# A change to a kernel

A Trainium2 kernel in Tile. Each change is traced through the code before it is run; then its result is given, and at the end why.

## The inputs

From the reference program:

~~~python
D_MODEL = 1024
BATCH = 1
SEQ = 256
DEPTH = 2
N_MIXERS = 4
HEAD_DIM = 64
Q_BLOCK = 128
D_FF = 2816
EPS = 1e-6
NEG = -1e30
FORCE = 1e9
NSA_HQ = 16
NSA_HKV = 4
CMP_BLOCK = 32
CMP_STRIDE = 16
CMP_HIDDEN = 256
SEL_BLOCK = 64
SEL_TOPK = 16
NSA_WINDOW = 512
NSA_IN = NSA_HQ * HEAD_DIM + 6 * NSA_HKV * HEAD_DIM + 3 * NSA_HQ
DIFF_H = 8
DIFF_IN = 3 * DIFF_H * 2 * HEAD_DIM
GDN_H = 8
GDN_DK = 128
GDN_DV = 128
GDN_CONV = 4
GDN_CHUNK = 64
GDN_QKV = GDN_H * (2 * GDN_DK + GDN_DV)
GDN_IN = GDN_QKV + 2 * GDN_H + GDN_H * GDN_DV
SWA_HQ = 16
SWA_HKV = 4
SWA_WINDOW = 128
SWA_IN = (SWA_HQ + 2 * SWA_HKV) * HEAD_DIM
kernel_name = "hybrid_nsa_diff_gdn_swa_macaron"
f32 = jnp.float32
~~~

The reference program's inputs, by name, type and shape:

~~~text
x: float32 [1, 256, 1024]
ffn1_norm: float32 [2, 1024]
ffn1_w_in: float32 [2, 1024, 5632]
ffn1_w_out: float32 [2, 2816, 1024]
mix_norm: float32 [2, 1024]
ffn2_norm: float32 [2, 1024]
ffn2_w_in: float32 [2, 1024, 5632]
ffn2_w_out: float32 [2, 2816, 1024]
nsa_w_in: float32 [1, 1024, 2608]
nsa_w_out: float32 [1, 1024, 1024]
nsa_q_norm: float32 [1, 64]
nsa_k_norm: float32 [1, 3, 64]
nsa_cmp_pos: float32 [1, 2, 32, 64]
nsa_cmp_w1: float32 [1, 2, 2048, 256]
nsa_cmp_w2: float32 [1, 2, 256, 64]
diff_w_in: float32 [1, 1024, 3072]
diff_w_out: float32 [1, 1024, 1024]
diff_q_norm: float32 [1, 64]
diff_k_norm: float32 [1, 64]
diff_lambda: float32 [1, 4, 64]
diff_subln: float32 [1, 128]
gdn_w_in: float32 [0, 1024, 4112]
gdn_w_out: float32 [0, 1024, 1024]
gdn_conv_w: float32 [0, 4, 3072]
gdn_a_log: float32 [0, 8]
gdn_dt_bias: float32 [0, 8]
gdn_o_norm: float32 [0, 128]
swa_w_in: float32 [0, 1024, 1536]
swa_w_out: float32 [0, 1024, 1024]
swa_q_norm: float32 [0, 64]
swa_k_norm: float32 [0, 64]
swa_sinks: float32 [0, 16]
~~~

## The kernel

This version passes the check below. Parts that the changes do not touch are left out, as marked.

~~~python
import math
from contextlib import ExitStack
import numpy as np
import concourse.bass as bass
import concourse.tile as tile
from concourse import mybir
from concourse._compat import with_exitstack
F32 = mybir.dt.float32
F32R = mybir.dt.float32r
I32 = mybir.dt.int32
AF = mybir.ActivationFunctionType
ALU = mybir.AluOpType
AX = mybir.AxisListType
P = 128
D = 1024
S = 256
KT = D // P
FF = 2816
NPAIR = FF // 256
EPS = 1e-6
DH = 64
HQ = 16
# ... lines 23 to 29 stand in the diff
C_R = 896
C_HM = 1152
C_RV = 1160
C_ONE = 1162
C_W = 1164
def _shape_constants():
# ... lines 36 to 40 left out
    slopes = 2.0 ** (-8.0 * np.arange(1, HQ + 1) / HQ)
    n = np.arange(NCMP)
    for tb in range(2):
# ... lines 44 to 55 left out
    return c
class Stream:
    def __init__(self, nc, wp, rb, sb):
        self.nc, self.wp, self.chunks = nc, wp, []
# ... lines 60 to 100 stand in the diff
                 nsa_w_in, nsa_w_out, nsa_q_norm, nsa_k_norm, nsa_cmp_pos, nsa_cmp_w1, nsa_cmp_w2,
                 diff_w_in, diff_w_out, diff_q_norm, diff_k_norm, diff_lambda, diff_subln, consts, out):
    nc = tc.nc
    pool = lambda name, bufs, **kw: ctx.enter_context(tc.tile_pool(name=name, bufs=bufs, **kw))
    cp = pool("cp", 1)
    xp = pool("xp", 1)
    wp = {k: pool("w" + k, 3) for k in ("raw", "hi", "lo")}
    wk = pool("wk", 2)
    bp = pool("bp", 1)
# ... lines 110 to 117 stand in the diff
        return f"{s}_{uid[0]}"
    def t8(name, dt=F32):
        return bp.tile([P, 2048], dt, tag="t8", bufs=5, name=nm(name))
    def t2(name, w=512, dt=F32):
        return wk.tile([P, 512], dt, tag="t2", bufs=8, name=nm(name))[:, :w]
    def t3(name, w=768):
        return wk.tile([P, 768], F32, tag="t3", bufs=3, name=nm(name))[:, :w]
    def tiny(name, w):
        return tp.tile([P, 32], F32, tag="tiny", bufs=24, name=nm(name))[:, :w]
    def halves(ap, n):
        return ap.rearrange("p (a b) -> p a b", a=n)
    x_nat = t8("xnat").rearrange("p (b d) -> p b d", b=2)
    xsrc = x[0].rearrange("(b p) d -> p b d", p=P)
    cst = cp.tile([P, C_W], F32, name="cst")
    rows_a = cp.tile([48, P], F32, name="rows_a")
    rows_b = cp.tile([40, P], F32, name="rows_b")
    gcol = cp.tile([P, 96], F32, name="gcol")
    w2sb = cp.tile([P, 2, 2, DH], F32, name="w2sb")
    lam = cp.tile([P, 256], F32, name="lam")
# ... lines 137 to 140 left out
    ident = cst[:, C_ID:C_ID + P]
    dp = cst[:, C_DP:C_DP + 256]
    biasc = cst[:, C_BC:C_BC + 512].rearrange("p (b h n) -> p b h n", b=2, n=NCMP)
    hmask = cst[:, C_HM:C_HM + 8]
# ... lines 145 to 151 stand in the diff
            o = 0
            for c0, wd in ranges:
# ... lines 154 to 160 stand in the diff
            for c in range(2):
# ... lines 162 to 168 stand in the diff
                src_cols("in", w_in, k0, 4, [(256 * p, 256), (FF + 256 * p, 256)])
            if p:
                src_cols("out", w_out, 2 * (p - 1), 2, [(0, D)])
        src_cols("out", w_out, 2 * (NPAIR - 1), 2, [(0, D)])
    def plan_proj(key, w, ranges, split):
        k0 = 0
        for nk in split:
            src_cols(key, w, k0, nk, ranges)
            k0 += nk
    def plan_op(w, order):
        for half, hg in order:
            src_cols("op%d%d" % (half, hg), w, 4 * hg, 4, [(512 * half, 512)])
    plan_ffn(ffn1_w_in[0], ffn1_w_out[0])
    wi = nsa_w_in[0]
    plan_proj("kc", wi, [(1024, 512)], (4, 4))
# ... lines 184 to 193 stand in the diff
    for key, c0 in (("dk0", 1024), ("dq0", 0), ("dv0", 2048), ("dk1", 1536), ("dq1", 512), ("dv1", 2560)):
# ... lines 195 to 225 stand in the diff
    posT = gcol[:, 56:88].rearrange("p (v i) -> p v i", v=2)
    def make_lambda():
        lpr = t2("lpr", 128)
        for c in range(2):
            nc.vector.tensor_tensor(lpr[:, c * DH:(c + 1) * DH], lam[:, 2 * c * DH:(2 * c + 1) * DH],
                                    lam[:, (2 * c + 1) * DH:(2 * c + 2) * DH], op=ALU.mult)
        lsum = tiny("lsum", 2)
        nc.vector.tensor_reduce(lsum, halves(lpr, 2), axis=AX.X, op=ALU.add)
        lexp = tiny("lexp", 2)
        nc.scalar.activation(lexp, lsum, AF.Exp)
        nc.vector.scalar_tensor_tensor(nlam, lexp[:, 1:2], -lam_init, lexp[:, 0:1], op0=ALU.add, op1=ALU.subtract)
    def rsqrt(v, n, out=None, np_=P):
        h, y, a = tiny("rh", n)[:np_], out if out is not None else tiny("ry", n)[:np_], tiny("ra", n)[:np_]
        nc.vector.tensor_scalar(h, v, -0.5, None, op0=ALU.mult)
        nc.vector.tensor_scalar(a.bitcast(I32), v.bitcast(I32), 1, None, op0=ALU.logical_shift_right)
        nc.vector.tensor_scalar(y.bitcast(I32), a.bitcast(I32), -1, 0x5F3759DF, op0=ALU.mult, op1=ALU.add)
        for _ in range(3):
# ... lines 243 to 246 left out
    class Norm:
        def __init__(self, g0):
            self.g0 = g0
            self.hi = xp.tile([P, KT, S], F32R, tag="xhi", name=nm("xhi"))
            self.lo = xp.tile([P, KT, S], F32R, tag="xlo", name=nm("xlo"))
# ... lines 252 to 265 left out
        def rms(self, ps):
            for tb in range(2):
                for c in range(2):
                    nc.tensor.matmul(ps[:, 2 * tb:2 * tb + 2], self.acc[:, c * S + tb * P:c * S + (tb + 1) * P], ones,
                                     start=(tb == 0 and c == 0), stop=c == 1, skip_group_check=True)
            v = tiny("v", 2)
            nc.vector.tensor_scalar(v, halves(ps[:, 0:4], 2)[:, :, 0], 1.0 / D, EPS, op0=ALU.mult, op1=ALU.add)
            self.r = xp.tile([P, 2], F32, tag="rcol", bufs=2, name=nm("rcol"))
            rsqrt(v, 2, self.r)
        def bcast(self, pb):
            for tb in range(2):
                nc.tensor.matmul(pb[:, tb * P:(tb + 1) * P], self.r[:, tb:tb + 1].to_broadcast([P, P]), ident,
                                 start=tb == 0, stop=True, skip_group_check=True)
            self.rb = xp.tile([P, S], F32, tag="rb", bufs=1, name=nm("rb"))
            nc.vector.tensor_copy(self.rb, pb[:, :S])
    def mm3(ps, wh, wl, xh, xl, start, stop):
        nc.tensor.matmul(ps, wh, xh, start=start, stop=False, skip_group_check=True)
        nc.tensor.matmul(ps, wh, xl, start=False, stop=False, skip_group_check=True)
        nc.tensor.matmul(ps, wl, xh, start=False, stop=stop, skip_group_check=True)
    def residual_bank(b, scale, nxt):
        xb = xT[:, 2 * b:2 * b + 2, :].rearrange("p k t -> p (k t)")
        nc.vector.scalar_tensor_tensor(xb, B[b], scale, xb, op0=ALU.mult, op1=ALU.add)
        nxt.bank(b)
    def ffn(nrm, nxt_g, last=False, first=False):
        hbuf = {}
        xn = None
        def stage1(p):
            gs = [B[4 + 2 * (p % 2)], B[5 + 2 * (p % 2)]]
            for half in range(2):
                hi, lo = W.next("in")
                hv = hi.rearrange("p (k c f) -> p k c f", k=4, c=2)
                lv = lo.rearrange("p (k c f) -> p k c f", k=4, c=2)
                for kk in range(4):
                    k = half * 4 + kk
                    for j in range(2):
# ... lines 301 to 310 stand in the diff
            sh = [t2("sh"), t2("sh")]
            for j in range(2):
                nc.vector.tensor_tensor(halves(ab[j], 2), halves(gs[j], 2), nrm.rb[:, None, :].to_broadcast([P, 2, S]), op=ALU.mult)
            for j in range(2):
# ... lines 315 to 317 left out
            for j in range(2):
                nc.scalar.copy(hh[:, j, :], sh[j][:, S:])
            for j in range(2):
                nc.vector.tensor_tensor(hl[:, j, :], sh[j][:, S:], hh[:, j, :].bitcast(F32), op=ALU.subtract)
            hbuf[p] = (hh, hl)
        def stage2(p, nxt=None):
            hh, hl = hbuf.pop(p)
            hi, lo = W.next("out")
            hv = hi.rearrange("p (j d) -> p j d", j=2)
            lv = lo.rearrange("p (j d) -> p j d", j=2)
            end = p == NPAIR - 1
            if last:
                for tb in range(2):
                    for ch in range(2):
                        yb = B[2 * tb + ch]
                        for j in range(2):
                            mm3(yb, hh[:, j, tb * P:(tb + 1) * P], hl[:, j, tb * P:(tb + 1) * P],
                                hv[:, j, ch * 512:(ch + 1) * 512], lv[:, j, ch * 512:(ch + 1) * 512],
                                p == 0 and j == 0, end and j == 1)
                        if end:
                            yo = t2("yo")
                            nc.vector.scalar_tensor_tensor(yo, yb, 0.5, xn[:, tb, ch * 512:(ch + 1) * 512],
                                                           op0=ALU.mult, op1=ALU.add)
                            nc.sync.dma_start(out[0, tb * P:(tb + 1) * P, ch * 512:(ch + 1) * 512], yo)
                return
            for d in range(KT):
                for j in range(2):
                    mm3(B[d // 2][:, (d % 2) * S:(d % 2 + 1) * S], hv[:, j, d * P:(d + 1) * P], lv[:, j, d * P:(d + 1) * P],
                        hh[:, j, :], hl[:, j, :], p == 0 and j == 0 and d % 2 == 0, end and j == 1)
                if end and d % 2:
# ... lines 348 to 358 stand in the diff
            if p == 0 and first:
# ... lines 360 to 367 stand in the diff
        nxt = Norm(nxt_g)
        stage2(NPAIR - 1, nxt)
        return nxt
    def proj(key, nrm, segs, split):
        tot = sum(sg[1] for sg in segs[0])
        k = 0
        for nk in split:
            hi, lo = W.next(key)
            hv = hi[:, :nk * tot].rearrange("p (k f) -> p k f", k=nk)
            lv = lo[:, :nk * tot].rearrange("p (k f) -> p k f", k=nk)
            for kk in range(nk):
                for tb in range(2):
                    o = 0
                    for ps, w, opens in segs[tb]:
                        mm3(ps, nrm.hi[:, k, tb * P:(tb + 1) * P], nrm.lo[:, k, tb * P:(tb + 1) * P],
                            hv[:, kk, o:o + w], lv[:, kk, o:o + w], k == 0 and opens, k == KT - 1)
                        o += w
                yield k
                k += 1
    def full(b):
        return [[(B[b], 512, True)], [(B[b + 1], 512, True)]]
    def qk_norm(b, nrm, r2, outs):
        ss = tiny("ss", 16)
        for tb in range(2):
# ... lines 392 to 395 left out
        for tb in range(2):
# ... lines 397 to 399 left out
        for tb in range(2):
# ... lines 401 to 405 left out
        nc.vector.tensor_tensor(r2, nrm.r, nrm.r, op=ALU.mult)
        nc.vector.tensor_scalar(r2, r2, 1.0 / DH, None, op0=ALU.mult)
        return r2
    def bias_tile(slope):
        b = wk.tile([P, 256], F32, tag="bias", bufs=3, name=nm("bias"))
        nc.gpsimd.tensor_scalar(b, dp, slope, None, op0=ALU.mult)
        return b
    def score_exp(ps, bias, p, mn, sm):
        nc.vector.tensor_tensor_reduce(p, ps, bias, 1.0, 3e38, op0=ALU.add, op1=ALU.min, accum_out=mn)
        nc.scalar.activation(p, p, AF.Exp, bias=mn, scale=-1.0, accum_out=sm)
    def out_proj(half, hg, oh, ol, nxt, scale):
        hi, lo = W.next("op%d%d" % (half, hg))
# ... lines 418 to 427 left out
        for _ in gen:
            pass
    class Fill:
        def __init__(self, gen):
            self.gen, self.live = gen, True
        def __call__(self, n=1):
            while self.live and n > 0:
                try:
                    next(self.gen)
# ... lines 437 to 439 left out
    def head_loop(n, qk, chain, tr, pv, fill, counts, mid=None):
        qk(0)
        chain(0)
        if mid:
            mid(0)
        for i in range(n):
            tr(i)
# ... lines 447 to 460 stand in the diff
        kcn = t8("kcn").rearrange("p (b h c d) -> p b h c d", b=2, h=8, c=2)
# ... lines 462 to 480 stand in the diff
        kn = [t2("kn"), t2("kn")]
        qk_norm(6, nrm, r2, kn)
        kd = t8("kd").rearrange("p (b h c d) -> p b h c d", b=2, h=8, c=2)
        for tb in range(2):
            nc.scalar.copy(kd[:, tb], halves(kn[tb], 8).unsqueeze(2).to_broadcast([P, 8, 2, DH]))
        kTh = t8("kTh", F32R).rearrange("p (h c s) -> p h c s", h=HKV, c=2)
        kTl = t8("kTl", F32R).rearrange("p (h c s) -> p h c s", h=HKV, c=2)
        def k_t(br, tb):
            pt = B[2 + tb]
            for h in range(HKV):
                nc.tensor.transpose(pt[:, h * P:(h + 1) * P], kd[:, tb, br * HKV + h].rearrange("p c d -> p (c d)"), ident)
            dst = kTh[:, :, br, tb * P:(tb + 1) * P]
            nc.scalar.activation(dst, halves(pt, HKV), AF.Copy, scale=gk[:, 1 + br:2 + br])
            nc.vector.scalar_tensor_tensor(kTl[:, :, br, tb * P:(tb + 1) * P], halves(pt, HKV), gk[:, 1 + br:2 + br],
                                           dst.bitcast(F32), op0=ALU.mult, op1=ALU.subtract)
        for k in proj("q0", nrm, full(0), (4, 4)):
            if k >= 4:
                k_t((k - 4) // 2, k % 2)
        def q_norm(b, dst):
            qn = [t2("qn"), t2("qn")]
            qk_norm(b, nrm, r2, qn)
            qhl = dst.rearrange("p (b h c d) -> p b h c d", b=2, h=8, c=2)
            for tb in range(2):
                t = qhl[:, tb]
                nc.scalar.copy(t[:, :, 0, :], halves(qn[tb], 8))
                nc.vector.tensor_tensor(t[:, :, 1, :], halves(qn[tb], 8), t[:, :, 0, :].bitcast(F32), op=ALU.subtract)
            return qhl
        qT = bp.tile([P, HQ, S], F32R, tag="qT", bufs=1, name=nm("qT"))
        def q_t(qhl, g, tb, hh, pt):
            for h in range(4):
                nc.tensor.transpose(pt[:, h * P:(h + 1) * P],
                                    qhl[:, tb, hh * 4 + h].rearrange("p c d -> p (c d)").bitcast(F32), ident)
            h0 = g * 8 + hh * 4
# ... lines 514 to 533 stand in the diff
        vb = []
        o = t8("o").rearrange("p (b f) -> p b f", b=2)
        oh = t8("oh", F32R).rearrange("p (k t) -> p k t", k=KT)
        ol = t8("ol", F32R).rearrange("p (k t) -> p k t", k=KT)
        oc_ = []
        def gates():
            nc.vector.tensor_scalar(gate, gate, 1.0, None, op0=ALU.add)
            nc.vector.reciprocal(gate, gate)
            for tb in range(2):
                nc.vector.tensor_scalar(fcg[:, tb, :], gv[:, tb, :, 0], rowv[:, tb:tb + 1], None, op0=ALU.mult)
        def mlp():
            for kv in range(2):
                for half in range(2):
                    raw, _ = W.next("w1")
                    wv = halves(raw, 8)
# ... lines 549 to 560 stand in the diff
            nc.vector.tensor_tensor(hg, hg, hx, op=ALU.mult)
            nc.scalar.activation(hg, hg, AF.Tanh)
# ... lines 563 to 569 stand in the diff
                                     w2sb[:, kv, c, :], start=c == 0, stop=c == 1, skip_group_check=True)
            cc, ck = t2("cc", 192), t2("ck", 128)
            nc.vector.tensor_copy(cc[:DH, :P], pc[:DH])
            css = tiny("css", 1)[:DH]
            nc.scalar.activation(cc[:DH, P:], cc[:DH, :DH], AF.Square, accum_out=css)
            cv = tiny("cv", 1)[:DH]
            nc.vector.tensor_scalar(cv, css, 1.0 / DH, EPS, op0=ALU.mult, op1=ALU.add)
            cr = rsqrt(cv, 1, np_=DH)
            for c in range(2):
                nc.vector.tensor_scalar(ck[:DH, c * DH:(c + 1) * DH], cc[:DH, :DH], cr[:, 0:1], None, op0=ALU.mult)
            yield
            pk = B[2]
            nc.tensor.transpose(pk[:, :DH], ck[:DH], ident[:DH, :DH])
            for g in range(2):
                nc.tensor.matmul(pk[:, (1 + g) * DH:(2 + g) * DH], cst[:DH, C_R + g * P:C_R + (g + 1) * P], cc[:DH, DH:P],
                                 start=True, stop=True, skip_group_check=True)
            kv_ = halves(pk[:, :DH], HKV)
# ... lines 587 to 589 left out
            vt_ = bp.tile([P, 2, 8, DH], F32, tag="kc2", bufs=2, name=nm("vb"))
# ... lines 591 to 595 left out
        def cmp_group(g):
            pes, fs = [], []
            for tb in range(2):
                ps = B[tb]
                for h in range(8):
                    nc.tensor.matmul(ps[:, h * 32:(h + 1) * 32], qT[:, 8 * g + h, tb * P:(tb + 1) * P],
                                     kcT[:, 2 * g + h // 4].rearrange("p c n -> p (c n)"), start=True, stop=True, skip_group_check=True)
            yield
            for tb in range(2):
                pv_ = B[tb][:, :256].rearrange("p (h c n) -> p h c n", h=8, c=2)
                sc = t2("csc", 128)
                sv = halves(sc, 8)
                nc.vector.tensor_tensor(sv, pv_[:, :, 0, :], biasc[:, tb, 8 * g:8 * g + 8, :], op=ALU.add)
                nc.vector.tensor_tensor(sv, pv_[:, :, 1, :], sv, op=ALU.add)
                mn = tiny("cmn", 8)
                nc.vector.tensor_reduce(mn, sv, axis=AX.X, op=ALU.min)
                nc.vector.tensor_tensor(sv, mn.unsqueeze(2).to_broadcast([P, 8, NCMP]), sv, op=ALU.subtract)
                pe = t2("cpe", 128)
                nc.scalar.activation(pe, sc, AF.Exp)
                sm = tiny("csm", 8)
                nc.vector.tensor_reduce(sm, halves(pe, 8), axis=AX.X, op=ALU.add)
                f = tiny("cf", 8)
                nc.vector.reciprocal(f, sm)
                nc.vector.tensor_tensor(f, f, fcg[:, tb, 8 * g:8 * g + 8], op=ALU.mult)
                pes.append(pe)
                fs.append(f)
                yield
            for tb in range(2):
                nc.tensor.transpose(B[tb][:, 256:384], pes[tb], ident)
                pcT = t2("pcT", 128)
                nc.scalar.copy(pcT, B[tb][:, 256:384])
                pes[tb] = pcT
            yield
            for tb in range(2):
                nc.tensor.matmul(B[tb], pes[tb], vb[g].rearrange("p h d -> p (h d)"), start=True, stop=True)
# ... lines 631 to 673 stand in the diff
            mn, sm = tiny("mn", 4), tiny("sm", 4)
            d["sm"] = sm
            for br in range(2):
                sl = slice(br * P, (br + 1) * P)
                score_exp(B[4][:, sl], d["bias"][:, P:], p[:, sl], mn[:, br:br + 1], sm[:, br:br + 1])
            for br in range(2):
                sl = slice(256 + br * 256, 512 + br * 256)
                score_exp(B[5][:, br * 256:(br + 1) * 256], d["bias"], p[:, sl], mn[:, 2 + br:3 + br], sm[:, 2 + br:3 + br])
        def tr(i):
            p = st[i]["p"]
            a, b = B[6], B[(7, 3)[i % 2]]
            for c in range(4):
                nc.tensor.transpose(a[:, c * P:(c + 1) * P], p[:, 256 + c * P:256 + (c + 1) * P], ident)
            for c in range(2):
                nc.tensor.transpose(b[:, c * P:(c + 1) * P], p[:, c * P:(c + 1) * P], ident)
            pT = st[i]["pT"] = t3("pT")
            nc.scalar.copy(pT[:, 256:], a)
            nc.vector.tensor_copy(pT[:, :256], b[:, :256])
        def pv(i):
            d = st.pop(i)
# ... lines 694 to 696 left out
            for br in range(2):
                v0 = br * 256 + kvh * DH
                nc.tensor.matmul(b[:, br * DH:(br + 1) * DH], pT[:, br * P:(br + 1) * P], vn[:, 0, v0:v0 + DH], start=True, stop=True,
                                 skip_group_check=True)
                for sb in range(2):
                    c = 256 + br * 256 + sb * P
                    nc.tensor.matmul(b[:, P + br * DH:P + (br + 1) * DH], pT[:, c:c + P], vn[:, sb, v0:v0 + DH],
                                     start=sb == 0, stop=sb == 1, skip_group_check=True)
            f = tiny("f", 4)
            nc.vector.reciprocal(f, sm)
            nc.vector.tensor_tensor(halves(f, 2), halves(f, 2), gv[:, :, i, 1:3], op=ALU.mult)
            tmp = t2("ot", 256)
            nc.vector.tensor_tensor(halves(tmp, 4), halves(b, 4), f.unsqueeze(2).to_broadcast([P, 4, DH]), op=ALU.mult)
# ... lines 710 to 721 stand in the diff
        run(out_proj(1, 1, oh, ol, nxt, 1.0))
        return nxt
    def diff(nrm, nxt_g):
# ... lines 725 to 729 left out
        def k_t(n, g, tb, pt):
            for c in range(4):
                nc.tensor.transpose(pt[:, c * P:(c + 1) * P], n[tb][:, c * P:(c + 1) * P], ident)
            nc.scalar.activation(kT[:, g * 4:g * 4 + 4, tb * P:(tb + 1) * P], halves(pt, 4), AF.Copy, scale=gk[:, 3:4])
        def q_t(n, g, tb, pt):
            for c in range(4):
                nc.tensor.transpose(pt[:, c * P:(c + 1) * P], n[tb][:, c * P:(c + 1) * P], ident)
            nc.scalar.copy(qT[:, g * 4:g * 4 + 4, tb * P:(tb + 1) * P], halves(pt, 4))
        def v_ev(g, b):
            for tb in range(2):
                nc.scalar.activation(vt[:, tb, g * 512:(g + 1) * 512], B[b + tb], AF.Copy, scale=nrm.r[:, tb:tb + 1])
        def normed(b, name):
            n = [t2(name), t2(name)]
# ... lines 743 to 750 stand in the diff
        for k in proj("dq0", nrm, full(6), (4, 4)):
            if k >= 6:
                k_t(kn, 0, k - 6, B[2 + k - 6])
        qn = normed(6, "qn")
        for k in proj("dv0", nrm, full(0), (4, 4)):
            if k >= 6:
                q_t(qn, 0, k - 6, B[2 + k - 6])
        v_ev(0, 0)
        ob = {}
        def sub_a(j):
            b = B[7]
            raw = ob[j] = t2("oraw")
            nc.vector.tensor_copy(raw, b)
        def sub_b(j, pt):
            raw = ob.pop(j)
            sq = t2("dsq")
            nc.scalar.activation(sq, raw, AF.Square)
# ... lines 768 to 777 left out
            dst = oh[:, 2 * j:2 * j + 2, :].rearrange("p h t -> p (h t)")
# ... lines 779 to 781 left out
            yield
        def filler():
            for _ in proj("dk1", nrm, full(2), (4, 4)):
                yield
            kn = normed(2, "kn")
            for k in proj("dq1", nrm, full(0), (4, 4)):
                if k >= 6:
                    k_t(kn, 1, k - 6, B[2 + k - 6])
                yield
            qn = normed(0, "qn")
            for k in proj("dv1", nrm, full(2), (4, 4)):
                if k >= 6:
                    q_t(qn, 1, k - 6, B[k - 6])
                yield
            v_ev(1, 2)
            yield from sub_b(0, B[0])
            yield from sub_b(1, B[1])
# ... lines 799 to 806 stand in the diff
                nc.tensor.matmul(B[4 + c][:, P:P + S], qT[pr, h, P:S], kT[pr, h, :], start=True, stop=True, skip_group_check=True)
            st[h] = dict(bias=bias)
        def chain(h):
            d = st[h]
            p = d["p"] = t3("p")
            mn, sm = tiny("mn", 4), tiny("sm", 4)
            d["sm"] = sm
            for c in range(2):
                sl = slice(c * P, (c + 1) * P)
                score_exp(B[4 + c][:, :P], d["bias"][:, P:], p[:, sl], mn[:, c:c + 1], sm[:, c:c + 1])
                sl = slice(256 + c * 256, 512 + c * 256)
                score_exp(B[4 + c][:, P:P + S], d["bias"], p[:, sl], mn[:, 2 + c:3 + c], sm[:, 2 + c:3 + c])
        def mid(h):
            d = st[h]
            p = d["p"]
            f = tiny("f", 4)
# ... lines 823 to 825 left out
            for tb in range(2):
                o0, w = (0, P) if tb == 0 else (256, S)
                nc.vector.tensor_scalar(p[:, o0 + w:o0 + 2 * w], p[:, o0 + w:o0 + 2 * w], f[:, 2 * tb + 1:2 * tb + 2], None,
                                        op0=ALU.mult)
                nc.vector.scalar_tensor_tensor(p[:, o0:o0 + w], p[:, o0:o0 + w], f[:, 2 * tb:2 * tb + 1],
                                               p[:, o0 + w:o0 + 2 * w], op0=ALU.mult, op1=ALU.add)
        def tr(h):
            p = st[h]["p"]
            for i, c in enumerate((0, 256, 256 + P)):
                nc.tensor.transpose(B[6][:, i * P:(i + 1) * P], p[:, c:c + P], ident)
            aT = st[h]["aT"] = t2("aT", 384)
            nc.scalar.copy(aT, B[6][:, :384])
        def pv(h):
            aT = st.pop(h)["aT"]
            vs = slice(h * P, (h + 1) * P)
            a = (h % 2) * 256
            nc.tensor.matmul(B[7][:, a:a + P], aT[:, :P], vt[:, 0, vs], start=True, stop=True, skip_group_check=True)
            for sb in range(2):
                nc.tensor.matmul(B[7][:, a + P:a + 2 * P], aT[:, (1 + sb) * P:(2 + sb) * P], vt[:, sb, vs],
                                 start=sb == 0, stop=sb == 1, skip_group_check=True)
# ... lines 846 to 852 stand in the diff
        nxt = Norm(nxt_g)
# ... lines 854 to 860 stand in the diff
    for b in range(4):
        for kk in range(2):
            for tb in range(2):
                nc.tensor.transpose(B[b][:, kk * S + tb * P:kk * S + (tb + 1) * P],
# ... lines 865 to 872 stand in the diff
    nrm = ffn(nrm, 24)
    nrm = diff(nrm, 40)
    ffn(nrm, None, last=True)
_INS = ["x", "ffn1_norm", "ffn1_w_in", "ffn1_w_out", "mix_norm", "ffn2_norm", "ffn2_w_in", "ffn2_w_out",
        "nsa_w_in", "nsa_w_out", "nsa_q_norm", "nsa_k_norm", "nsa_cmp_pos", "nsa_cmp_w1", "nsa_cmp_w2",
        "diff_w_in", "diff_w_out", "diff_q_norm", "diff_k_norm", "diff_lambda", "diff_subln"]
_OUTS = [((1, S, D), "float32")]
def kernel(**inputs):
    import concourse.bacc as _bacc
    from concourse.bass_utils import run_bass_kernel_spmd as _run
    nc = _bacc.Bacc("TRN2", target_bir_lowering=False, num_devices=1)
    arrays, args = {}, []
    data = {name: np.ascontiguousarray(inputs[name]) for name in _INS}
    data["consts"] = _shape_constants()
    for name, a in data.items():
        arrays[f"in_{name}_dram"] = a
        args.append(nc.dram_tensor(f"in_{name}_dram", a.shape, mybir.dt.from_np(a.dtype), kind="ExternalInput").ap())
    for i, (shape, dtype) in enumerate(_OUTS):
        args.append(nc.dram_tensor(f"out_{i}_dram", shape, mybir.dt.from_np(np.dtype(dtype)), kind="ExternalOutput").ap())
# ... lines 892 to 895 left out
~~~

## The check

Each version is built for the chip and then run in the instruction-level simulator with its race detector on. The run must end, and the outputs must be finite and agree with the reference within bounds. A version can fail by a data race, a semaphore race, a deadlock, NaN or inf, wrong values, a read of memory that it has not written, or a refusal by the build. The simulator fills memory that was never written with NaN and refuses most reads of bytes that still belong to an earlier tile. Tile gives a tile its slot at its first write; tiles of one tag take their slots in the order in which the code first writes them, while other ready work may be reordered; a deadlock over slots is found when the kernel is built.

## Change 1, to the kernel above

~~~diff
--- before.py
+++ after.py
@@ -23,7 +23,6 @@
 HKV = 4
 NCMP = 16
 BIG = 1e35
-MANUAL = True
 C_ID = 0
 C_DP = 128
 C_BC = 384
@@ -60,41 +59,55 @@
         self.rb, self.ahead = rb, sb - 1
         self.raw, self.split = {}, {}
         self.nl = self.ns = self.i = 0
+        self.done = 0
+        self.eager = True
+        self.pool = 0
     def _load(self):
         i = self.nl
         raw = self.wp["raw"].tile([P, 2048], F32, tag="raw", name=f"raw{i}")
         self.chunks[i][2](raw)
         self.raw[i] = raw
         self.nl += 1
-    def _split(self):
+    def _piece(self, step):
         i = self.ns
-        _, w, _, pieces = self.chunks[i]
-        raw = self.raw.pop(i)
-        if pieces:
-            hi = self.wp["hi"].tile([P, 2048], F32R, tag="hi", name=f"whi{i}")
-            lo = self.wp["lo"].tile([P, 2048], F32R, tag="lo", name=f"wlo{i}")
-            step = w // pieces
-            for c in range(0, w, step):
-                sl = slice(c, c + step)
-                self.nc.scalar.copy(hi[:, sl], raw[:, sl])
-                self.nc.vector.tensor_tensor(lo[:, sl], raw[:, sl], hi[:, sl].bitcast(F32), op=ALU.subtract)
-            self.split[i] = (hi, lo)
+        _, w, _, split = self.chunks[i]
+        raw = self.raw[i]
+        if split:
+            if self.done == 0:
+                self.split[i] = (self.wp["hi"].tile([P, 2048], F32R, tag="hi", name=f"whi{i}"),
+                                 self.wp["lo"].tile([P, 2048], F32R, tag="lo", name=f"wlo{i}"))
+            hi, lo = self.split[i]
+            a, b = self.done, min(w, self.done + step)
+            self.nc.scalar.copy(hi[:, a:b], raw[:, a:b])
+            m = b - int((b - a) * self.pool) // 64 * 64
+            self.nc.vector.tensor_tensor(lo[:, a:m], raw[:, a:m], hi[:, a:m].bitcast(F32), op=ALU.subtract)
+            if m < b:
+                self.nc.gpsimd.tensor_tensor(lo[:, m:b], raw[:, m:b], hi[:, m:b].bitcast(F32), op=ALU.subtract)
+            self.done = b
         else:
             self.split[i] = (raw, None)
-        self.ns += 1
-    def prefetch(self):
-        n = len(self.chunks)
-        while True:
-            while self.nl < min(n, self.ns + self.rb):
-                self._load()
-            if self.ns >= min(n, self.i + self.ahead):
-                return
-            self._split()
+            self.done = w
+        if self.done == w:
+            self.raw.pop(i)
+            self.ns += 1
+            self.done = 0
+        self.loads()
+    def loads(self):
+        while self.nl < min(len(self.chunks), self.ns + self.rb):
+            self._load()
+    def pump(self, n=1, step=2048):
+        self.loads()
+        while n > 0 and self.ns < min(len(self.chunks), self.i + self.ahead):
+            self._piece(step)
+            n -= 1
     def next(self, key):
         i = self.i
         assert self.chunks[i][0] == key, (self.chunks[i][0], key)
+        while self.ns <= i:
+            self._piece(2048)
         self.i += 1
-        self.prefetch()
+        if self.eager:
+            self.pump(99)
         return self.split.pop(i)
 @with_exitstack
 def trunk_kernel(ctx, tc, x, ffn1_norm, ffn1_w_in, ffn1_w_out, mix_norm, ffn2_norm, ffn2_w_in, ffn2_w_out,
@@ -110,8 +123,7 @@
     tp = pool("tp", 2)
     pp = pool("pp", 1, space=bass.MemoryType.PSUM)
     B = [pp.tile([P, 512], F32, name=f"bank{i}") for i in range(8)]
-    if MANUAL:
-        ctx.enter_context(tc.manual_schedule())
+    ctx.enter_context(tc.manual_schedule())
     uid = [0]
     def nm(s):
         uid[0] += 1
@@ -145,7 +157,7 @@
     rowv = cst[:, C_RV:C_RV + 2]
     ones = cp.tile([P, 2], F32, name="ones")
     W = Stream(nc, wp, 3, 3)
-    def src_cols(key, w, k0, nk, ranges, pieces=1):
+    def src_cols(key, w, k0, nk, ranges):
         tot = sum(r[1] for r in ranges)
         def fn(raw):
             v = raw[:, :nk * tot].rearrange("p (k f) -> p k f", k=nk)
@@ -154,7 +166,7 @@
                 nc.sync.dma_start(v[:, :, o:o + wd],
                                   w[k0 * P:(k0 + nk) * P, c0:c0 + wd].rearrange("(k p) f -> p k f", p=P))
                 o += wd
-        W.chunks.append((key, nk * tot, fn, pieces))
+        W.chunks.append((key, nk * tot, fn, True))
     def src_w1(kv, i0):
         def fn(raw):
             v = raw.rearrange("p (i f) -> p i f", i=8)
@@ -162,7 +174,7 @@
                 r0 = (16 * c + i0) * DH
                 nc.sync.dma_start(v[c * DH:(c + 1) * DH],
                                   nsa_cmp_w1[0, kv, r0:r0 + 8 * DH, :].rearrange("(i d) f -> d i f", d=DH))
-        W.chunks.append(("w1", 2048, fn, 0))
+        W.chunks.append(("w1", 2048, fn, False))
     def plan_ffn(w_in, w_out):
         for p in range(NPAIR):
             for k0 in (0, 4):
@@ -184,10 +196,10 @@
     plan_proj("k", wi, [(1536, 256), (2048, 256)], (4, 4))
     plan_proj("q0", wi, [(0, 512)], (4, 4))
     plan_proj("v", wi, [(1792, 256), (2304, 304)], (3, 3, 2))
-    plan_proj("q1", wi, [(512, 512)], (4, 4))
     for kv in range(2):
         src_w1(kv, 0)
         src_w1(kv, 8)
+    plan_proj("q1", wi, [(512, 512)], (4, 4))
     plan_op(nsa_w_out[0], ((0, 0), (1, 0), (0, 1), (1, 1)))
     plan_ffn(ffn2_w_in[0], ffn2_w_out[0])
     plan_ffn(ffn1_w_in[1], ffn1_w_out[1])
@@ -195,31 +207,31 @@
         plan_proj(key, diff_w_in[0], [(c0, 512)], (4, 4))
     plan_op(diff_w_out[0], ((0, 0), (1, 0), (0, 1), (1, 1)))
     plan_ffn(ffn2_w_in[1], ffn2_w_out[1])
-    nc.sync.dma_start(rows_a[0:16, :], ffn1_norm.rearrange("l (k p) -> (l k) p", p=P))
-    nc.sync.dma_start(cst[:, :P], consts[:, :P])
     nc.sync.dma_start(x_nat[:, :, :512], xsrc[:, :, :512])
+    nc.scalar.dma_start(rows_a[0:16, :], ffn1_norm.rearrange("l (k p) -> (l k) p", p=P))
+    nc.scalar.dma_start(cst[:, :P], consts[:, :P])
     nc.sync.dma_start(x_nat[:, :, 512:], xsrc[:, :, 512:])
     nc.vector.memset(ones, 1.0)
     for i, g in enumerate((mix_norm, ffn2_norm)):
-        nc.scalar.dma_start(rows_a[16 + 16 * i:32 + 16 * i, :], g.rearrange("l (k p) -> (l k) p", p=P))
+        nc.gpsimd.dma_start(rows_a[16 + 16 * i:32 + 16 * i, :], g.rearrange("l (k p) -> (l k) p", p=P))
     xT = xp.tile([P, KT, S], F32, name="xT")
     def setup_late():
-        nc.scalar.dma_start(cst[:, P:], consts[:, P:])
+        nc.gpsimd.dma_start(cst[:, P:], consts[:, P:])
         for c in range(2):
             cs = slice(c * DH, (c + 1) * DH)
-            nc.scalar.dma_start(rows_b[0:1, cs], nsa_q_norm)
-            nc.scalar.dma_start(rows_b[1:4, cs], nsa_k_norm[0])
-            nc.scalar.dma_start(rows_b[4:5, cs], diff_q_norm)
-            nc.scalar.dma_start(rows_b[5:6, cs], diff_k_norm)
+            nc.gpsimd.dma_start(rows_b[0:1, cs], nsa_q_norm)
+            nc.gpsimd.dma_start(rows_b[1:4, cs], nsa_k_norm[0])
+            nc.gpsimd.dma_start(rows_b[4:5, cs], diff_q_norm)
+            nc.gpsimd.dma_start(rows_b[5:6, cs], diff_k_norm)
             for kv in range(2):
-                nc.scalar.dma_start(rows_b[8 + 16 * kv:24 + 16 * kv, cs], nsa_cmp_pos[0, kv, 16 * c:16 * c + 16, :])
-        nc.scalar.dma_start(rows_b[6:7, :], diff_subln)
-        nc.scalar.dma_start(rows_b[7:8, :], diff_subln)
-        nc.scalar.dma_start(w2sb, nsa_cmp_w2[0].rearrange("v (c p) d -> p v c d", p=P))
-        nc.scalar.dma_start(lam, bass.AP(tensor=diff_lambda.tensor, offset=diff_lambda.offset, ap=[[0, P], [1, 256]]))
+                nc.gpsimd.dma_start(rows_b[8 + 16 * kv:24 + 16 * kv, cs], nsa_cmp_pos[0, kv, 16 * c:16 * c + 16, :])
+        nc.gpsimd.dma_start(rows_b[6:7, :], diff_subln)
+        nc.gpsimd.dma_start(rows_b[7:8, :], diff_subln)
+        nc.gpsimd.dma_start(w2sb, nsa_cmp_w2[0].rearrange("v (c p) d -> p v c d", p=P))
+        nc.gpsimd.dma_start(lam, bass.AP(tensor=diff_lambda.tensor, offset=diff_lambda.offset, ap=[[0, P], [1, 256]]))
     def setup_late2():
-        nc.tensor.transpose(B[0][:, :40], rows_b, ident[:40, :40])
-        nc.vector.tensor_copy(gcol[:, 48:88], B[0][:, :40])
+        nc.tensor.transpose(B[1][:, :40], rows_b, ident[:40, :40])
+        nc.vector.tensor_copy(gcol[:, 48:88], B[1][:, :40])
         nc.vector.tensor_scalar(gk[:, :3], gcol[:, 49:52], gcol[:, 48:49], -0.125, op0=ALU.mult, op1=ALU.mult)
         nc.vector.tensor_scalar(gk[:, 3:4], gcol[:, 53:54], gcol[:, 52:53], -0.125, op0=ALU.mult, op1=ALU.mult)
         nc.vector.tensor_scalar(gsub, gcol[:, 54:55], 1.0 - lam_init, None, op0=ALU.mult)
@@ -301,10 +313,13 @@
                         for c in range(2):
                             mm3(gs[j][:, c * S:(c + 1) * S], hv[:, kk, c, j * P:(j + 1) * P], lv[:, kk, c, j * P:(j + 1) * P],
                                 nrm.hi[:, k, :], nrm.lo[:, k, :], k == 0 and c == 0, k == KT - 1)
-                if p == 0 and half == 0:
-                    nrm.rms(B[0])
-            if p == 0:
-                nrm.bcast(B[1])
+                    if p == 0 and k == 6:
+                        nrm.rms(B[0])
+                    if p == 1 and k == 1:
+                        nrm.bcast(B[1])
+                        evac(0)
+        def evac(p):
+            gs = [B[4 + 2 * (p % 2)], B[5 + 2 * (p % 2)]]
             hh = halves(t2("hh", 512, F32R), 2)
             hl = halves(t2("hl", 512, F32R), 2)
             ab = [t2("ab"), t2("ab")]
@@ -348,11 +363,13 @@
                     residual_bank(d // 2, 0.5, nxt)
         for p in range(NPAIR):
             stage1(p)
+            if p:
+                evac(p)
             if p == 0 and last:
                 xn = t8("xn").rearrange("p (b d) -> p b d", b=2)
                 for tb in range(2):
                     for ch in range(2):
-                        pt = B[2 * tb + ch]
+                        pt = B[2 + ch]
                         for kk in range(4):
                             nc.tensor.transpose(pt[:, kk * P:(kk + 1) * P], xT[:, ch * 4 + kk, tb * P:(tb + 1) * P], ident)
                         nc.scalar.copy(xn[:, tb, ch * 512:(ch + 1) * 512], pt)
@@ -360,8 +377,6 @@
                 setup_late()
             if p:
                 stage2(p - 1)
-            if p == 3 and first:
-                pass
         if last:
             stage2(NPAIR - 1)
             return None
@@ -447,14 +462,18 @@
             if i + 1 < n:
                 qk(i + 1)
                 chain(i + 1)
+            W.pump(1, 1024)
             fill(counts[i])
+            W.pump(1, 1024)
             if mid and i + 1 < n:
                 mid(i + 1)
             pv(i)
+    NSA_FILL = [3, 3, 3, 4, 4, 5, 5, 1, 1, 2, 2, 2, 2, 2, 2, 2]
     def nsa(nrm, nxt_g):
         for k in proj("kc", nrm, full(4), (4, 4)):
-            if k == 3:
-                nrm.rms(B[6])
+            if k == 5:
+                nrm.rms(B[0])
+            if k == 6:
                 setup_late2()
         r = nrm.r
         r2 = r2_of(nrm)
@@ -462,19 +481,21 @@
         for tb in range(2):
             nc.scalar.activation(kcn[:, tb], halves(B[4 + tb], 8).unsqueeze(2).to_broadcast([P, 8, 2, DH]), AF.Copy,
                                  scale=r[:, tb:tb + 1])
-        kc2 = [bp.tile([P, HKV, 272], F32, tag="kc2", bufs=2, name=nm("kc2")) for _ in range(2)]
+        kc2 = [bp.tile([P, 16, 65], F32, tag="kc2", bufs=2, name=nm("kc2")) for _ in range(2)]
+        for kv in range(2):
+            nc.gpsimd.tensor_copy(kc2[kv][:, :, 64], posT[:, kv, :])
+            nc.gpsimd.memset(kc2[kv][DH:, :, :64].rearrange("p l (h n) -> p l h n", h=HKV)[:, :, :, 15], 0.0)
         def kc_t(kv, tb):
-            pt = B[2 + (2 * kv + tb) % 2]
+            pt = B[2 + tb]
             for h in range(HKV):
                 nc.tensor.transpose(pt[:, h * P:(h + 1) * P], kcn[:, tb, kv * HKV + h].rearrange("p c d -> p (c d)"), ident)
-            for c in range(2):
-                ps = slice(c * DH, (c + 1) * DH)
-                o0 = tb * P + (16 if c == 0 else 0)
-                nc.vector.tensor_tensor(kc2[kv][ps, :, o0:o0 + P].rearrange("p h (n l) -> p h n l", l=16),
-                                        pt[ps].rearrange("p (h n l) -> p h n l", h=HKV, l=16),
-                                        posT[ps, kv, None, None, :].to_broadcast([DH, HKV, 8, 16]), op=ALU.add)
-        for kv in range(2):
-            nc.gpsimd.memset(kc2[kv][DH:, :, 256:272], 0.0)
+            dst = kc2[kv][:, :, :64].rearrange("p l (h n) -> p h n l", h=HKV)
+            src = pt.rearrange("p (h n l) -> p h n l", h=HKV, l=16)
+            nc.scalar.copy(dst[:DH, :, tb * 8:tb * 8 + 8], src[:DH])
+            if tb:
+                nc.vector.tensor_copy(dst[DH:, :, 7:15], src[DH:])
+            else:
+                nc.vector.tensor_copy(dst[DH:, :, 0:7], src[DH:, :, 1:8])
         for k in proj("k", nrm, full(6), (4, 4)):
             if k >= 4:
                 kc_t((k - 4) // 2, k % 2)
@@ -514,20 +535,20 @@
             (nc.scalar.copy if hh else nc.vector.tensor_copy)(qT[:, h0:h0 + 4, tb * P:(tb + 1) * P], halves(pt, 4))
         qhl0 = q_norm(0, t8("qhl", F32R))
         vsegs = [[(B[2][:, 0:256], 256, True), (B[3][:, 0:304], 304, True)],
-                 [(B[2][:, 256:512], 256, False), (B[4][:, 0:304], 304, True)]]
+                 [(B[2][:, 256:512], 256, False), (B[7][:, 0:304], 304, True)]]
         for k in proj("v", nrm, vsegs, (3, 3, 2)):
             if k >= 4:
                 j = k - 4
-                q_t(qhl0, 0, j % 2, j // 2, B[(5, 6, 7, 0)[j]])
+                q_t(qhl0, 0, j % 2, j // 2, B[(4, 5, 6, 0)[j]])
         vn = bp.tile([P, 2, 512], F32, tag="vn", name=nm("vn"))
         gate = bp.tile([P, 2, 48], F32, tag="gate", name=nm("gate"))
         nr = tiny("nr", 2)
         nc.vector.tensor_scalar(nr, r, -1.0, None, op0=ALU.mult)
         for tb in range(2):
-            nc.scalar.activation(gate[:, tb, :], B[3 + tb][:, 256:304], AF.Exp, scale=nr[:, tb:tb + 1])
+            nc.scalar.activation(gate[:, tb, :], B[3 + 4 * tb][:, 256:304], AF.Exp, scale=nr[:, tb:tb + 1])
         for tb in range(2):
             nc.scalar.activation(vn[:, tb, 0:256], B[2][:, tb * 256:(tb + 1) * 256], AF.Copy, scale=r[:, tb:tb + 1])
-            nc.scalar.activation(vn[:, tb, 256:512], B[3 + tb][:, 0:256], AF.Copy, scale=r[:, tb:tb + 1])
+            nc.scalar.activation(vn[:, tb, 256:512], B[3 + 4 * tb][:, 0:256], AF.Copy, scale=r[:, tb:tb + 1])
         gv = gate.rearrange("p b (h c) -> p b h c", c=3)
         fcg = bp.tile([P, 2, HQ], F32, tag="fcg", name=nm("fcg"))
         kcT = bp.tile([P, HKV, 2, NCMP], F32R, tag="kcT", name=nm("kcT"))
@@ -549,12 +570,15 @@
                     for c in range(2):
                         for ii in range(8):
                             i = half * 8 + ii
-                            nc.tensor.matmul(B[2][:, (kv * 2 + c) * DH:(kv * 2 + c + 1) * DH], wv[:, ii, c * P:(c + 1) * P],
-                                             kc2[kv][:, :, 16 + i:16 + i + 241:16],
+                            nc.tensor.matmul(B[2][:, (kv * 2 + c) * 65:(kv * 2 + c + 1) * 65], wv[:, ii, c * P:(c + 1) * P],
+                                             kc2[kv][:, i, :],
                                              start=(kv == 0 and i == 0 and c == 0), stop=i == 15, skip_group_check=True)
                         yield
             hx, hg = t2("hx", 256), t2("hg", 256)
-            nc.vector.tensor_copy(hx, B[2][:, :256])
+            hb = tiny("hb", 4)
+            h65 = B[2][:, :260].rearrange("p (c n) -> p c n", n=65)
+            nc.scalar.copy(hb, h65[:, :, 64])
+            nc.vector.tensor_tensor(halves(hx, 4), h65[:, :, :64], hb.unsqueeze(2).to_broadcast([P, 4, 64]), op=ALU.add)
             nc.vector.tensor_tensor(hg, hx, hx, op=ALU.mult)
             c0 = math.sqrt(2.0 / math.pi)
             nc.vector.tensor_scalar(hg, hg, c0 * 0.044715, c0, op0=ALU.mult, op1=ALU.add)
@@ -563,7 +587,7 @@
             nc.vector.tensor_scalar(hg, hg, 1.0, 0.5, op0=ALU.add, op1=ALU.mult)
             nc.vector.tensor_tensor(hx, hx, hg, op=ALU.mult)
             yield
-            pc = B[2][:, 256:384]
+            pc = B[2][:, 320:448]
             for kv in range(2):
                 for c in range(2):
                     nc.tensor.matmul(pc[:DH, kv * DH:(kv + 1) * DH], hx[:, (kv * 2 + c) * DH:(kv * 2 + c + 1) * DH],
@@ -631,43 +655,54 @@
                 nc.vector.tensor_tensor(halves(oc_[0][:, tb, g * 512:(g + 1) * 512], 8), halves(B[tb], 8),
                                         fs[tb].unsqueeze(2).to_broadcast([P, 8, DH]), op=ALU.mult)
                 yield
+        def o_add(hp):
+            cs = slice(hp * P, (hp + 1) * P)
+            nc.gpsimd.tensor_tensor(o[:, :, cs], o[:, :, cs], oc_[0][:, :, cs], op=ALU.add)
         def o_pair(hp, pt):
             cs = slice(hp * P, (hp + 1) * P)
-            nc.gpsimd.tensor_tensor(o[:, :, cs], o[:, :, cs], oc_[0][:, :, cs], op=ALU.add)
             for tb in range(2):
                 nc.tensor.transpose(pt[:, tb * P:(tb + 1) * P], o[:, tb, cs], ident)
             nc.scalar.copy(oh[:, hp, :], pt[:, :S])
             nc.vector.tensor_tensor(ol[:, hp, :], pt[:, :S], oh[:, hp, :].bitcast(F32), op=ALU.subtract)
         def filler():
             gates()
-            for _ in proj("q1", nrm, full(0), (4, 4)):
-                yield
-            qhl1 = q_norm(0, xp.tile([P, 2048], F32R, tag="xlo", name=nm("qhl")))
             m = mlp()
-            for _ in range(3):
+            for _ in range(8):
                 next(m)
                 yield
+            pq = proj("q1", nrm, full(0), (4, 4))
+            for k in pq:
+                if k in (2, 5):
+                    yield
+                    next(m)
+                yield
+            oc_.append(xp.tile([P, 2048], F32, tag="xhi", name=nm("oc")).rearrange("p (b f) -> p b f", b=2))
+            qhl1 = q_norm(0, xp.tile([P, 2048], F32R, tag="xlo", name=nm("qhl")))
+            next(m)
+            yield
+            yield from cmp_group(0)
             for j in range(4):
                 q_t(qhl1, 1, j % 2, j // 2, B[j % 2])
                 if j % 2:
                     yield
-            yield from m
-            oc_.append(xp.tile([P, 2048], F32, tag="xhi", name=nm("oc")).rearrange("p (b f) -> p b f", b=2))
-            yield from cmp_group(0)
+            for hp in range(4):
+                o_add(hp)
             yield from cmp_group(1)
             for hp in range(4):
                 o_pair(hp, B[2])
                 yield
             yield from out_proj(0, 0, oh, ol, None, 1.0)
         st = {}
+        biases = [bias_tile(2.0 ** (-(i + 1) / 2.0)) for i in range(2)]
         def qk(i):
             kvh = i // 4
-            bias = bias_tile(2.0 ** (-(i + 1) / 2.0))
             for n, kk in enumerate((kTh, kTl)):
                 nc.tensor.matmul(halves(B[4][:, :256], 2), qT[:, i, 0:P], kk[:, kvh, :, 0:P], start=n == 0, stop=n == 1)
             for n, kk in enumerate((kTh, kTl)):
                 nc.tensor.matmul(halves(B[5], 2), qT[:, i, P:S], kk[:, kvh], start=n == 0, stop=n == 1)
-            st[i] = dict(bias=bias)
+            st[i] = dict(bias=biases.pop(0))
+            if i + 2 < HQ:
+                biases.append(bias_tile(2.0 ** (-(i + 3) / 2.0)))
         def chain(i):
             d = st[i]
             p = d["p"] = t3("p")
@@ -710,12 +745,16 @@
             tv = tmp.rearrange("p (b c d) -> p b c d", b=2, c=2)
             nc.gpsimd.tensor_tensor(o[:, :, i * DH:(i + 1) * DH], tv[:, :, 0], tv[:, :, 1], op=ALU.add)
         fill = Fill(filler())
-        head_loop(HQ, qk, chain, tr, pv, fill, [2] * HQ)
+        W.eager = False
+        head_loop(HQ, qk, chain, tr, pv, fill, NSA_FILL)
+        W.eager = True
         fill(1000)
         for hp in range(4, 6):
+            o_add(hp)
             o_pair(hp, B[6 + hp % 2])
         run(out_proj(1, 0, oh, ol, None, 1.0))
         for hp in range(6, 8):
+            o_add(hp)
             o_pair(hp, B[6 + hp % 2])
         nxt = Norm(nxt_g)
         run(out_proj(0, 1, oh, ol, nxt, 1.0))
@@ -743,8 +782,9 @@
             qk_norm(b, nrm, r2, n)
             return n
         for k in proj("dk0", nrm, full(4), (4, 4)):
-            if k == 3:
-                nrm.rms(B[6])
+            if k == 5:
+                nrm.rms(B[0])
+            if k == 6:
                 make_lambda()
         r2 = r2_of(nrm)
         kn = normed(4, "kn")
@@ -799,8 +839,11 @@
             yield from out_proj(0, 0, oh, ol, None, 1.0)
             yield from out_proj(1, 0, oh, ol, None, 1.0)
         st = {}
+        biases = [bias_tile(2.0 ** (-(h + 1))) for h in range(2)]
         def qk(h):
-            bias = bias_tile(2.0 ** (-(h + 1)))
+            bias = biases.pop(0)
+            if h + 2 < 8:
+                biases.append(bias_tile(2.0 ** (-(h + 3))))
             for c in range(2):
                 pr = slice(c * DH, (c + 1) * DH)
                 nc.tensor.matmul(B[4 + c][:, :P], qT[pr, h, 0:P], kT[pr, h, 0:P], start=True, stop=True, skip_group_check=True)
@@ -846,7 +889,9 @@
             if h % 2:
                 sub_a(h // 2)
         fill = Fill(filler())
+        W.eager = False
         head_loop(8, qk, chain, tr, pv, fill, [8, 8, 8, 2, 4, 3, 3, 0], mid)
+        W.eager = True
         run(sub_b(2, B[4]))
         fill(1000)
         run(sub_b(3, B[5]))
@@ -854,7 +899,7 @@
         run(out_proj(0, 1, oh, ol, nxt, 1.0))
         run(out_proj(1, 1, oh, ol, nxt, 1.0))
         return nxt
-    W.prefetch()
+    W.loads()
     nc.tensor.transpose(B[4][:, :16], rows_a[:16, :], ident[:16, :16])
     nc.vector.tensor_copy(gcol[:, :16], B[4][:, :16])
     nrm = Norm(0)
@@ -865,8 +910,12 @@
                                     x_nat[:, tb, (2 * b + kk) * P:(2 * b + kk + 1) * P], ident)
         nc.vector.tensor_copy(xT[:, 2 * b:2 * b + 2, :].rearrange("p k t -> p (k t)"), B[b])
         nrm.bank(b)
+        if b:
+            W.pump(1, 512)
+    W.pump(1, 512)
+    W.pump(99, 1024)
     nc.tensor.transpose(B[4][:, :48], rows_a, ident[:48, :48])
-    nc.vector.tensor_copy(gcol[:, :48], B[4][:, :48])
+    nc.vector.tensor_copy(gcol[:, 16:48], B[4][:, 16:48])
     nrm = ffn(nrm, 16, first=True)
     nrm = nsa(nrm, 32)
     nrm = ffn(nrm, 8)
~~~

### Trace

1. What the diff alters, in order.
 - Constants: `MANUAL` goes and manual scheduling is always on.
 - `Stream`: chunk splits come in pieces (`done`, `eager`, `pool`), with `pump` and `loads`; tags raw/hi/lo, 3 slots each.
 - Plan: the four w1 chunks now precede the two q1 chunks.
 - Setup: small loads move to the gpsimd and scalar queues; `setup_late2` uses B[1].
 - `ffn`: `rms` at k==6, `bcast(B[1])` plus `evac(0)` at p==1, k==1; `xn` uses B[2+ch].
 - `head_loop`: two `W.pump(1, 1024)` calls around `fill(counts[i])`.
 - `nsa`: `NSA_FILL`, kc2 as [P,16,65], v segment in B[7], a position column in the mlp, `o_add` cut out of `o_pair`, filler reordered, biases two ahead.
 - `diff`: `rms(B[0])` at k==5, biases two ahead, eager off in the loop.
 - Start: pumps between bank transposes; gcol copy restricted to 16:48.

2. Stream slots. After `next`, chunk i-1 is in use and `ns < i + 2` admits chunks i and i+1, so three hi/lo tiles live in three slots. A piece of chunk m has m ≤ i+1, so its raw slot's former holder m-3 ≤ i-2 has already been consumed. Can a w1 chunk block this, since `self.split[i] = (raw, None)` keeps raw in use after `ns` advances? Call the first w1 chunk j. After the last v `next`, i = j, `ns` reaches j+2 and loads reach j+4; loads j+3 and j+4 wait on the sync queue for the matmuls of j and j+1. Those matmuls need only loads j and j+1, which stand earlier on the queue. No cycle.

3. Partial splits. With step 1024, w = 2048: a=0,b=1024, then a=1024,b=2048, then `ns += 1`. If `next` arrives half way, `while self.ns <= i: self._piece(2048)` takes min(2048, 1024+2048) = 2048 and finishes. `pool` = 0 gives m = b, so the gpsimd branch is never emitted.

4. `ffn`. `rms` writes `self.r` at p=0; `bcast` writes `rb` in p=1 before `evac(0)` reads it. Gate banks for p=0 are B[4], B[5] and for p=1 B[6], B[7], so evacuating 0 during stage1(1) touches neither of the latter. B[1] is read out into `rb` before `stage2(0)` opens it. In the last ffn, `xn` uses B[2] and B[3] twice, each copied out in between; `stage2(0)` comes later in the code.

5. kc2 layout. The lower half gets `dst[:DH, :, tb*8:tb*8+8]`, time 16n+l. The upper half needs time 16(n+1)+l: tb=0 puts source blocks 1..7 at n 0..6, tb=1 puts blocks 8..15 at n 7..14, and n=15 is memset. Column 64 is posT, copied after `setup_late2` at k==6. All 65 columns of every l are written before the matmuls. The outputs take 4*65 = 260 columns of B[2]; one start at kv=0,i=0,c=0 clears the bank's bits, and the other regions then overwrite first, as the Trainium skill's has_written rule states. `pc` at 320:448 is beyond 260. `hb` picks column 64 of each region and is added to its 64 neighbours, which matches the old addition by linearity. The one difference is n=15, whose mask lies in lines left out.

6. Biases. At qk(i), biases i, i+1 and i+2 are live, three slots; i+2 takes the slot of i-1, whose `chain(i-1)` reads were issued earlier. It closes.

7. Does group 1 of qT exist before qk(8)? qk(8) is issued in trip i=7 before that trip's fill, so only fills 0..6 precede it: 3+3+3+4+4+5+5 = 27 resumptions. Filler yields:
 - mlp loop: 8.
 - q1: eight k plus two extra at k=2 and 5, 10, total 18.
 - after `q_norm` and `next(m)`: 19.
 - `cmp_group(0)`: 1 + 2 + 1 + 2 = 6, total 25.
 - q_t: a yield after j=1 (26) and after j=3 (27).
Resumption 27 stops just after the fourth `q_t`. qT heads 8..15 are complete exactly in time.

8. `oc_` takes tag xhi and `qhl1` tag xlo after the `pq` loop has ended, so nrm.hi and nrm.lo have had their last reads. Whether `next(m)` number 11 meets a yield depends on left-out lines; nothing is concluded from it.

9. What does resumption 28 do, and when? `NSA_FILL[7]` = 1, so it is run in trip i=7 at `fill(counts[i])`. It leaves the q_t loop and runs
 `for hp in range(4): o_add(hp)`
before `cmp_group(1)` reaches its first yield. `o_add(3)` is `o[:, :, 384:512]` read, added to `oc_` and written in place; these columns hold heads 6 and 7.

10. Who writes head 7? Only `pv(7)`, by `nc.gpsimd.tensor_tensor(o[:, :, i * DH:(i + 1) * DH], ...)` with columns 448:512. In `head_loop` the order of a trip is `tr`, `qk`, `chain`, pump, `fill(counts[i])`, pump, `pv(i)`. So in trip 7 `o_add(3)` is issued before `pv(7)`. Heads 0..6 were written by trips 0..6; head 7 was not.

11. Could the order be saved by dependency tracking? No: `o_add(3)` comes first in the code, so `pv(7)`'s write is ordered after its read. Could the count be off by one in the code's favour? Resumption 28 would have to yield before the adds, but between `yield` 27 and the adds there is only the end of the `for j` loop. The printed yields of `cmp_group` include one inside its last `for tb` loop, so six stands. The old filler did the add inside `o_pair`, after both compressed groups, at two steps a trip.

12. What bytes are read? t8 has five slots: x_nat, kcn, kd, kTh, kTl fill them, then qhl and o reuse. `o` received its slot at `pv(0)`; columns 448:512 of both blocks have not been written as `o`, so they still hold an earlier tile's bytes (kcn by rotation). The simulator refuses such a read. Were it let through, `pv(7)` would then overwrite head 7 and lose its compressed branch, giving wrong values.

13. Remaining places. `o_add(4..7)` runs after the loop, when all pv are issued, and before `Norm(nxt_g)` takes xhi again. In `diff`, `rms(B[0])` precedes later use of B[0] and is read out at once. The gcol 16:48 copy leaves 0:16 from the first copy.

14. Weighing: the only fault found is the early `o_add(3)`. It is certain on every schedule and is met in the first mixer, before any output. It should appear as a read of bytes not yet written as `o`; wrong values for head 7 would be second.

Verdict before the run: it reads memory that it has not written, or goes out of bounds (chance of passing: 4 in 100).

### Result

The version read memory that it had not written, or went out of bounds.

~~~text
RuntimeError: Attempt to read data for sbuf tensor o_121_2731 (id: 268) accessed memory that's potentially conflicting with
  - kcn_90_2337 (line 132, id: 220)
~~~

## Trying a fix

Steps 9 to 12 found it: o_121_2731 is `o`, and kcn_90_2337 the earlier tile step 12 named, whose bytes `o_add(3)` reads before `pv(7)`. The adds must follow trip 7; placing them after `cmp_group(1)` keeps them ahead of every `o_pair`, with trips to spare.

~~~diff
--- before.py
+++ after.py
@@ -686,7 +686,7 @@
                 if j % 2:
                     yield
+            yield from cmp_group(1)
             for hp in range(4):
                 o_add(hp)
-            yield from cmp_group(1)
             for hp in range(4):
                 o_pair(hp, B[2])
~~~

Resumptions 28 to 33 now run `cmp_group(1)`, and the adds come in resumption 34, in trip 11, after `pv(7)`. Group 1 writes columns 512 onward of `oc_[0]`, so the moved adds lose nothing. The yield counts and tile allocations stay as they were. Later code, such as the pumps and the lookahead in `diff`, has not been reached in simulation and could still hide a second fault, though the printed lines show none. Chance of passing: 88 in 100.

The patched version passed the check.

The patch cures the fault: the run passed, so no add reads `o` ahead of its `pv`; the patched version was not run on a chip. It gives up the early adds: all four now stand in `o_pair(0)`'s resumption, with no `yield` between. "The adds must follow trip 7" is too wide: only `o_add(3)` must follow `pv(7)`, since `o_add(0)` to `o_add(2)` read heads 0 to 5. No other printed place needed mending to pass the check.

## Why change 1 failed

The rule, from the check's terms, is that most reads of a tile's bytes before that tile writes them are refused, this in-place add's among them. The kernel before the change added inside `o_pair`, after both `cmp_group` calls; at two steps a trip that fell after the loop's 32 steps. A chip would be harmed (not run): by the code's order `pv(7)` then overwrites the sum, and head 7 loses its compressed branch.

The trace in hindsight. Steps 7, 9 and 10 decided it, and they hold: the fills before trip 7 and the yields up to the last `q_t` both come to 27. Step 12 named the slot's earlier holder rightly. Step 5 left the mask of n=15 to left-out lines, and step 8 the yield met by `next(m)`; the patched version keeps both and passes, so neither fails this check. Step 12's overwriting of head 7 stays not run, since the patched version adds after `pv(7)`.

To carry over. When a read of a tile, such as an in-place add, is moved earlier in a filler generator, count the yields against the per-trip fill counts and check that the write of every part it reads, here each head's `pv`, is issued before it.
